# A change to a kernel

A Trainium2 kernel in raw Bass. Each change is traced through the code before it is run; then its result is given, and at the end why.

## The inputs

From the reference program:

~~~python
D_MODEL = 1024
BATCH = 1
SEQ = 512
DEPTH = 2
GRID_W = 64
CTX_LEN = 256
HEAD_DIM = 64
BRANCH_WIDTH = D_MODEL // 2
N_BRANCH = 4
NA_HEADS = BRANCH_WIDTH // HEAD_DIM
NA_KR = 8
NA_KC = 16
SW_HEADS = BRANCH_WIDTH // HEAD_DIM
SW_KV_HEADS = 2
SW_WINDOW = 128
SW_BLOCK = 128
GLA_HEADS = 4
GLA_DK = BRANCH_WIDTH // 2
GLA_DV = BRANCH_WIDTH
GLA_RANK = 16
GLA_TAU = 16.0
GLA_CHUNK = 64
HY_WIDTH = BRANCH_WIDTH
HY_CONV = 3
HY_EMB = 33
HY_FFN = 64
HY_TARGET = 1e-2
HY_FAST_PCT = 0.3
HY_SLOW_PCT = 1.5
ROPE_BASE = 10000.0
EPS = 1e-6
NEG_INF = -1e30
F32 = jnp.float32
IN_WIDTHS = (
    BRANCH_WIDTH, BRANCH_WIDTH, BRANCH_WIDTH, BRANCH_WIDTH,
    BRANCH_WIDTH, SW_KV_HEADS * HEAD_DIM, SW_KV_HEADS * HEAD_DIM, BRANCH_WIDTH,
    GLA_DK, GLA_DK, GLA_DV, GLA_RANK, GLA_RANK, BRANCH_WIDTH,
    3 * HY_WIDTH, BRANCH_WIDTH,
    N_BRANCH * D_MODEL,
)
IN_TOTAL = sum(IN_WIDTHS)
kernel_name = "hybrid_dit_parallel_mixers"
_drawn_inputs = setup_inputs
def setup_inputs(seed: int = 0) -> dict:
    key = jax.random.key(seed)
    ks = jax.random.split(key, 28)
    nrm = lambda k, shape, scale: jax.random.normal(k, shape, jnp.float32) * scale
    d = D_MODEL
    return {
        "x": nrm(ks[0], (BATCH, SEQ, d), 1.0),
        "c": nrm(ks[1], (BATCH, d), 1.0),
        "ctx": nrm(ks[2], (BATCH, CTX_LEN, d), 1.0),
        "c_ctx": nrm(ks[3], (d,), 1.0),
        "norm_w": 1.0 + nrm(ks[4], (DEPTH, d), 0.02),
        "w_mod": nrm(ks[5], (DEPTH, d, 3 * d), d ** -0.5),
        "b_mod": nrm(ks[6], (DEPTH, 3 * d), 0.01),
        "w_in": nrm(ks[7], (DEPTH, d, IN_TOTAL), d ** -0.5),
        "rpb": nrm(ks[8], (DEPTH, NA_HEADS, 2 * NA_KR - 1, 2 * NA_KC - 1), 0.5),
        "sink": nrm(ks[9], (DEPTH, SW_HEADS), 0.5),
        "w_alpha_up": nrm(ks[10], (DEPTH, 2, GLA_RANK, GLA_DK), GLA_RANK ** -0.5),
        "b_alpha": nrm(ks[11], (DEPTH, 2, GLA_DK), 0.1),
        "gla_norm_w": 1.0 + nrm(ks[12], (DEPTH, GLA_DV // GLA_HEADS), 0.02),
        "conv_w": nrm(ks[13], (DEPTH, HY_CONV, 3 * HY_WIDTH), HY_CONV ** -0.5),
        "conv_b": nrm(ks[14], (DEPTH, 3 * HY_WIDTH), 0.01),
        "filt_w1": nrm(ks[15], (DEPTH, HY_EMB, HY_FFN), HY_EMB ** -0.5),
        "filt_b1": nrm(ks[16], (DEPTH, HY_FFN), 0.1),
        "filt_w2": nrm(ks[17], (DEPTH, HY_FFN, HY_FFN), HY_FFN ** -0.5),
        "filt_b2": nrm(ks[18], (DEPTH, HY_FFN), 0.1),
        "filt_w3": nrm(ks[19], (DEPTH, HY_FFN, HY_FFN), HY_FFN ** -0.5),
        "filt_b3": nrm(ks[20], (DEPTH, HY_FFN), 0.1),
        "filt_freq": 1.0 + nrm(ks[21], (DEPTH, HY_FFN), 0.02),
        "filt_wout": nrm(ks[22], (DEPTH, HY_FFN, 2 * HY_WIDTH), HY_FFN ** -0.5),
        "filt_bias": nrm(ks[23], (DEPTH, HY_WIDTH), 0.5),
        "w_branch": nrm(ks[24], (DEPTH, N_BRANCH, BRANCH_WIDTH, d), BRANCH_WIDTH ** -0.5),
        "w_out": nrm(ks[25], (DEPTH, d, d), d ** -0.5),
        "final_norm_w": 1.0 + nrm(ks[26], (d,), 0.02),
    }
def setup_inputs(seed=0):
    import zlib
    import numpy as np
    out = dict(_drawn_inputs(seed))
    spreads = {}
    factors = {'b_mod': 2.842,
     'sink': 8.0,
     'b_alpha': 2.767,
     'gla_norm_w': 7.987,
     'conv_b': 22.799,
     'filt_freq': 8.0,
     'final_norm_w': 8.388,
     'rpb': 5.449}
    for name, (base, spread) in spreads.items():
        noise = np.random.default_rng([zlib.crc32(name.encode()), seed]).standard_normal(out[name].shape)
        drawn = base * np.exp(spread * noise) if base else spread * noise
        out[name] = __import__('jax').numpy.asarray(drawn.astype(out[name].dtype))
    for name, factor in factors.items():
        out[name] = (out[name] * factor).astype(out[name].dtype)
    return out
~~~

## The kernel

This version passes the check below. Parts that the changes do not touch are left out, as marked.

~~~python
import math
from contextlib import ExitStack
import numpy as np
import concourse.bass as bass
from concourse import mybir
F32 = mybir.dt.float32
F32R = mybir.dt.float32r
BF16 = mybir.dt.bfloat16
I32 = mybir.dt.int32
ALU = mybir.AluOpType
ACT = mybir.ActivationFunctionType
AX = mybir.AxisListType.X
D_MODEL, SEQ, CTX, DEPTH = 1024, 512, 256, 2
T = SEQ + CTX
# ... lines 15 to 30 left out
TILES = {
    "D": [("u", i, UH + 128 * i, False) for i in range(12)] + [("gd", i, GH + 128 * i, False) for i in range(4)],
# ... lines 33 to 37 left out
    "B": [("kb", 0, KB, True), ("vb", 0, VB, True)] + [("qb", i, QB, False) for i in range(4)]
         + [("gb", i, GB + 128 * i, False) for i in range(4)],
}
MIXERS = ("D", "C", "A", "B")
BRANCH = {"A": 0, "B": 1, "C": 2, "D": 3}
MOD_TILES = 3 * KT
BRANCH_TILES = 6
MOD_AT = {"start": [(0, m) for m in range(2 * KT)],
          "norm0": [(0, m) for m in range(2 * KT, 2 * KT + 5)],
          "Dc": [(0, m) for m in range(2 * KT + 5, MOD_TILES)] + [(1, m) for m in range(20)],
          "norm1": [(1, m) for m in range(20, MOD_TILES)]}
HYENA_MODS = (MOD_AT["Dc"][:6], MOD_AT["Dc"][15:], [])
FILTER_MODS = MOD_AT["Dc"][6:15]
MOD_PLACES = ("start", "norm0", "Dc", "norm1")
MOD_NO = {lm: n for n, lm in enumerate(lm for p in MOD_PLACES for lm in MOD_AT[p])}
def mods(place):
    return [("mod",) + lm for lm in MOD_AT[place]]
def tile_order():
    order = mods("start")
    for L in range(DEPTH):
        order += mods(f"norm{L}")
        for b in MIXERS:
            for i, ti in enumerate(TILES[b]):
                order.append(("proj", L) + ti[:2])
                if (L, b, i) == (0, "C", 1):
                    order += mods("Dc")
# ... lines 64 to 74 left out
Y_AT = {"D": 0, "C": 3072, "A": 6144, "B": 9216}
KSPEC, FWD, INV, FWD_C, INV_C = 3072, 7168, 9216, 11264, 12288
# ... lines 77 to 82 left out
BQ, BK, BV, BROPE, BTMP = 12288, 15360, 16128, 16896, 17920
VT_AT = {"C": GAT, "A": AP_, "B": BTMP + 3072}
# ... lines 85 to 88 left out
FHF, FHB, FDEC = ZSPEC, ZSPEC + 2048, HV
# ... lines 90 to 93 left out
MOD_COL = {"start": 3 * 512, "norm0": 2 * 512, "Dc": T, "norm1": 6 * 512}
NORM_COL = 4 * 512
VALUES = ("va", "vb", "vg")
# ... lines 97 to 99 left out
def build(nc, wstream, xT, params, zembT, filt_w, filt_wout, decay, dft, dft_c, idft, idft_c,
          bias, rope, rot, alpha_w, masks_f, masks_b, masks_u, x_mid, v_mid, out):
    with ExitStack() as ctx:
# ... lines 103 to 119 left out
        rotm = sb("rotm", [128, 128])
# ... lines 121 to 123 left out
        mod = sb("mod", [128, DEPTH, MOD_TILES, 2])
# ... lines 125 to 129 left out
        pf = ctx.enter_context(nc.psum_tensor("psum", [128, 8 * 512], F32))
        def at(off, *shape):
            n = int(np.prod(shape))
            v = ar[:, off:off + n]
            if len(shape) == 1:
                return v
            names = "abcd"[:len(shape)]
            return v.rearrange(f"p ({' '.join(names)}) -> p {' '.join(names)}",
                               **{k: s for k, s in zip(names, shape)})
# ... lines 139 to 151 left out
        mod_tr = sem("mod_tr")
        mod_done = sem("mod_done")
# ... lines 154 to 157 left out
        v_done = sem("v_done")
# ... lines 159 to 164 left out
        tile_ready = sem("tile_ready")
        drained = [sem("drained0"), sem("drained1")]
# ... lines 167 to 188 left out
        hy_inv = sem("hy_inv")
# ... lines 190 to 215 left out
        rope_in = sem("rope_in")
        rope_rot = sem("rope_rot")
        rope_done = sem("rope_done")
# ... lines 219 to 242 left out
                eng.wait_ge(mg_unit, MG(key[1]) + 4 * key[2] + key[3] + 1)
            else:
                eng.wait_ge(tile_ready, tile_no[key[1:]] + 1)
        def next_split(key, ahead=2):
            n = SPLIT_NO[key] + ahead
            return n if n < len(SPLITS) else None
        def value_no(L, what, i):
            return 9 * L + {"vg": 0, "va": 4, "vb": 8}[what] + i
        def width(L, needed):
            return T if L < DEPTH - 1 or needed else SEQ
        def pair(t):
            return (t % 2) * 1024
# ... lines 255 to 261 stand in the diff
            eng.drain().then_inc(phase_done, 1)
        def barrier(eng, n):
            arrive(eng)
            eng.wait_ge(phase_done, 4 * n)
        def filter_steps(nt):
            return 4 + 3 * nt
        def dec_at(run):
            return at(FWD_C if run == 2 else FDEC, 4, 512)
        def spectrum_pair(nt, i):
            first = i if 2 * i < nt else nt // 2 + i
            return first, first + nt // 2
        def early_parts(eng, L, part):
            for what, i, _, _ in TILES["C"][:2]:
# ... lines 275 to 278 left out
        def units(mixer, L):
            nq = 4 + (2 if L < DEPTH - 1 else 0)
# ... lines 281 to 291 left out
        for L in range(DEPTH):
            for b in ("A", "B"):
# ... lines 294 to 297 left out
        hy_runs = [(0, False), (0, True), (1, False)]
        HYN = {False: dict(nt=4, t0=0, n=SEQ), True: dict(nt=2, t0=4, n=CTX)}
        HYT = [HYN[is_c]["nt"] for _, is_c in hy_runs]
# ... lines 301 to 338 left out
        def _(pool):
# ... lines 340 to 349 left out
            def spectrum_products(L):
# ... lines 351 to 354 left out
                for j in (1, 3):
                    zc, zn, kc, kn = zs[:, j, :], zs[:, 4 + j, :], ks[:, j, :], ks[:, 4 + j, :]
                    for out, a, b, op in ((t1, zn, kn, ALU.mult), (t2, zn, kc, ALU.mult), (zn, zc, kn, ALU.mult),
                                          (zn, zn, t2, ALU.add), (zc, zc, kc, ALU.mult), (zc, zc, t1, ALU.subtract)):
# ... lines 359 to 363 left out
            pool.dma_start(at(FW_C, 192)[0:64, :], filt_w[0]).then_inc(ctx_in, 16)
            pool.dma_start(at(X_AT, KT, T), xT).then_inc(x_in, 16)
            for dst, src in ((rotm[:, :], rot), (ident_b[:, :], masks_b[:, 0:128]),
                             (bmask[:, :, :], masks_b[:, 128:384].rearrange("p (a b) -> p a b", a=2)),
                             (cmask[:, :, :], masks_b[:, 384:384 + 2 * T].rearrange("p (a b) -> p a b", a=2)),
                             (umask[:, :, :], masks_u.rearrange("p (a b) -> p a b", a=2))):
                pool.dma_start(dst, src).then_inc(mask_in, 16)
            for L in range(DEPTH):
                last = L == DEPTH - 1
                if L == 0:
                    barrier(pool, PH(L, "filter"))
                    pool.wait_ge(norm_ps, 1)
# ... lines 376 to 386 stand in the diff
                pool.wait_ge(v_done, value_no(L, "va", 3) + 1)
                pool.dma_start(v_mid[L].rearrange("(t p) c -> p t c", p=128), at(AV, 6, 512)[:, 0:4, :]).then_inc(v_out, 16)
                pool.wait_ge(v_out, 16 * (L + 1))
                rows = v_mid[L].rearrange("(r c) f -> r c f", c=GRID_W)
                for j, c0 in enumerate(NATTEN_COL0):
                    for k in range(2):
                        for r in range(4):
                            pool.dma_start(at(AVB[j], 2, 512)[32 * r:32 * r + 32, k, :],
                                           rows[4 * k + r, c0:c0 + 32, :]).then_inc(vblk_in, 16)
                for j in range(2, 4):
                    pool.wait_ge(at_max, unit0[L, "A"] + 8 * (j - 1))
                    pool.dma_start(at(ABIAS + 2048 * (j % 2), 8, 256), bias[L, j]).then_inc(bias_in[j % 2], 16)
                pool.wait_ge(at_o, unit0[L, "A"] + len(units("A", L)))
                pool.dma_start(at(BROPE, 2, 512), rope).then_inc(rope_in, 16)
                pool.wait_ge(at_y, last_at_y(L, "B"))
# ... lines 402 to 414 left out
        def _(pe):
            def mod_tile(L, m, place):
                key = ("mod", L, m)
                j = MOD_AT[place].index((L, m))
                if j == 0 and MOD_PLACES.index(place) >= 2:
                    pe.wait_ge(mod_done, MOD_PLACES.index(place))
# ... lines 421 to 434 left out
            def split_product(out, w, src, k, first, last):
                pe.matmul(out, w_hi[:, w, k, :], h_hi[:, k, src], start=first, stop=False)
                pe.matmul(out, w_hi[:, w, k, :], h_lo[:, k, src], start=False, stop=False)
                return pe.matmul(out, w_lo[:, w, k, :], h_hi[:, k, src], start=False, stop=last)
            def transpose_values(L, mixer, what, i):
                n = value_no(L, what, i)
                wait_tile(pe, L, what, i)
                if n:
                    pe.wait_ge(v_done, n)
# ... lines 444 to 447 left out
            def project(L, mixer, tiles):
                turned = None
                for n in tiles:
# ... lines 451 to 456 left out
                    for c0, c1 in ((0, SEQ), (SEQ, width(L, need))):
                        if c1 == c0:
                            continue
                        for k in range(KT):
                            if n == 0 and mixer == "D" and c0 == 0:
                                pe.wait_ge(h_ready, 2 * KT * L + k + 1)
                            mm = split_product(pf[:, pair(t) + c0:pair(t) + c1], SPLIT_NO[key] % 2, slice(c0, c1), k,
                                               k == 0, k == KT - 1)
                    mm.then_inc(tile_ready, 1)
                    if mixer == "A" and n == 0:
                        gla_squares(L, 1)
                    if mixer == "A" and n == 1:
                        pe.wait_ge(gl_rd, 4 * (L + 1))
# ... lines 470 to 475 stand in the diff
                        pe.wait_ge(mod_done, MOD_PLACES.index(f"norm{L}") + 1)
                    if (L, mixer) == (1, "D"):
                        filter_step(HYN[False], 2, n)
            def filter_step(c, run, step):
                nt, n = c["nt"], c["n"]
                base_d, base_a = FD(run), FA(run)
                h3, wo = at(FH0, 512)[0:64, :], at(FWO, 1024)[0:64, :]
                if step < 3:
                    k = step
                    ze, w123 = at(FZE_C if run == 1 else FZE, 512 if run != 1 else CTX), at(FW_C if run == 1 else FW, 3, 64)
                    src = (ze[0:33, 0:n], at(FH0, 512)[0:64, 0:n], at(FH1, 512)[0:64, 0:n])[k]
                    w = w123[0:33, 0, :] if k == 0 else w123[0:64, k, :]
# ... lines 488 to 493 left out
                    pe.matmul(pf[0:64, 2048:2048 + n], w, src, start=True, stop=True).then_inc(filt_pe, 1)
# ... lines 495 to 509 left out
                else:
                    i, p = divmod(step - 4 - nt, 2)
                    if (i, p) == (0, 0):
                        pe.wait_ge(filt_dve, base_d + 3 + 2 * nt + 2)
                        pe.wait_ge(*((fwd_in, 16 * (hy_runs[run][0] + 1)) if nt == 4 else (dftc_in, 32)))
# ... lines 515 to 518 left out
                    src = hs if 2 * i < nt else hd
# ... lines 520 to 523 left out
                    for t in range(nt // 2):
                        mm = pe.matmul(pf[:, 512 * (5 + p):512 * (6 + p)], fwd[:, p * nt // 2 + t, 128 * i:128 * i + 128],
                                       src[:, p * nt // 2 + t, :], start=(t == 0), stop=(t == nt // 2 - 1))
# ... lines 527 to 533 left out
            def hyena(run):
                L, is_c = hy_runs[run]
# ... lines 536 to 543 left out
                if not is_c:
                    for j in range(6 if L < DEPTH - 1 else 4):
# ... lines 546 to 553 left out
                    pe.wait_ge(hy_ztok, ZT(L) + (6 if L < DEPTH - 1 else 4))
# ... lines 555 to 564 left out
                for lm in HYENA_MODS[run]:
                    mod_tile(*lm, "Dc")
# ... lines 567 to 569 left out
                for cc in range(4):
# ... lines 571 to 574 left out
                    for p in range(2):
                        for j in range(nt):
                            src = at(KSPEC, 8, 512)[:, j if j < lt else nt + j - lt, f] if p == 0 else \
                                zs[:, lt + j if j < lt else nt + j, f]
                            mm = pe.matmul(pf[:, col + p * n // 2:col + (p + 1) * n // 2], src, inv[:, p * nt + j, :],
                                           start=(j == 0), stop=(j == nt - 1))
                    mm.then_inc(hy_inv, 1)
            def gla_alpha(L, hp, d):
                N = 2 * L + hp
                lr = at(LR, T)
                if (hp, d) == (0, 0):
                    wait_tile(pe, L, "lr", 0)
                    pe.wait_ge(aw_in, 16 * (L + 1))
                    pe.wait_ge(hy_out, 4 * len([r for r in hy_runs if r[0] <= L]))
                elif d == 0:
                    pe.wait_ge(v_done, value_no(L, "vg", 3) + 1)
# ... lines 591 to 613 left out
            def gla(L):
# ... lines 615 to 624 left out
                for hp in range(2):
# ... lines 626 to 656 left out
                        pe.wait_ge(gl_atc, 4 * N + 2 * e + 2)
                        pe.wait_ge(gl_state, 2 * N + 2)
                        for tt in range(nto):
                            o = pf[:, base + 128 * tt:base + 128 * tt + 128]
                            pe.matmul(o, v[:, tt, vc], A[:, e, 0, 128 * tt:128 * tt + 128], start=True, stop=False)
                            pe.matmul(o, v[:, tt, vc], A[:, e, 1, 128 * tt:128 * tt + 128], start=False, stop=False)
                            for p in range(2):
                                for d in range(2):
                                    mm = pe.matmul(o[:, 64 * p:64 * p + 64], S[rows, d, state_slot(d, 2 * tt + p), :],
                                                   E[rows, d, 0, 128 * tt + 64 * p:128 * tt + 64 * p + 64],
                                                   start=False, stop=(p == 1 and d == 1))
                        mm.then_inc(gl_o, 1)
# ... lines 669 to 682 stand in the diff
                v_ = at(AV, 6, 512) if A else at(BV, 6, 128)
                pt_at = APT if A else BTMP + 1280
                us = units(mixer, L)
                u0 = unit0[L, mixer]
                wait_tile(pe, L, "ga" if A else "gb", 3)
                wait_tile(pe, L, "ga" if A else "gb", 2)
                pe.wait_ge(v_done, value_no(L, "va" if A else "vb", 3 if A else 0) + 1)
                if not A:
                    pe.wait_ge(rope_done, 5 * (L + 1))
                    pe.wait_ge(at_y, last_at_y(L, "A"))
                def scores(n):
                    q, i, p = us[n]
# ... lines 695 to 718 left out
                def transposes(n):
                    q, i, p = us[n]
                    P = at((AP_ if A else BTMP) + 640 * p, 640)
                    pe.wait_ge(at_p, u0 + n + 1)
                    if n >= 2:
                        pe.wait_ge(at_ptc[p], (u0 + n) // 2)
                    nb = len(key_blocks(mixer, q))
                    for c in range(min(nb, 4)):
                        mm = pe.transpose(pf[:, 2048 + 512 * p + 128 * c:2048 + 512 * p + 128 * c + 128],
                                          P[:, 128 * c:128 * c + 128], ident[:, :])
                    if nb == 5:
                        pe.wait_ge(at_y, qt0[L, mixer] + turned[0])
                        pe.wait_ge(at_ptc[1 - p], (u0 + n + 1) // 2)
                        mm = pe.transpose(pf[:, 3072:3200], P[:, 512:640], ident[:, :])
                    mm.then_inc(at_pt, 1)
# ... lines 734 to 754 left out
                        for p in range(2):
                            pe.wait_ge(at_ptc[p], (u0 + n) // 2 + 1)
                    turned[0] = q + 1
                    if qt0[L, mixer] + q:
                        pe.wait_ge(at_y, qt0[L, mixer] + q)
                    pe.wait_ge(at_on, qt0[L, mixer] + q + 1)
                    o = at(AO if A else BTMP + 2560, 512)
                    for f in range(4):
                        mm = pe.transpose(pf[:, 3072 + 128 * f:3072 + 128 * f + 128], o[:, 128 * f:128 * f + 128], ident[:, :])
                    mm.then_inc(at_ot, 1)
                scores(0)
                scores(1)
# ... lines 767 to 775 stand in the diff
                        turn(q - 1, n)
                    values(n)
                    values(n + 1)
                turn(us[-1][0])
            def merge(L):
                g0, s0 = POS["gate", L, 0, 0], SPLIT_NO["gate", L, 0, 0]
                last = L == DEPTH - 1
                pe.wait_ge(at_y, last_at_y(L, "B"))
                with pe.Fori(0, KT // 2) as it:
                    for v in range(8):
                        bi = v % 4
                        n = g0 + gate_place(v)
                        nb = g0 + BRANCH_TILES * (v // 4) + (2, 5)[bi // 2]
# ... lines 789 to 791 left out
                        src = y["ABCD"[bi]]
                        for c0, c1 in ((0, SEQ), (SEQ, T)):
                            if last and c0:
                                continue
                            for k in range(4):
                                mm = pe.matmul(pf[:, 2048 * (v % 2) + 1024 + c0:2048 * (v % 2) + 1024 + c1],
                                               slot_br[:, nb % SLOTS, bi % 2, k, :], src[:, k, c0:c1],
# ... lines 799 to 824 left out
            for step in range(filter_steps(4)):
                filter_step(HYN[False], 0, step)
                if step == 0:
                    pe.wait_ge(csil_ready, 1)
                    pe.wait_ge(const_in, 16)
                mod_tile(*MOD_AT["start"][step], "start")
            barrier(pe, PH(0, "filter"))
            for L in range(DEPTH):
                norm(L)
                for lm in MOD_AT[f"norm{L}"]:
                    mod_tile(*lm, f"norm{L}")
                if L == 0:
# ... lines 837 to 856 stand in the diff
            mm = pe.matmul(pf[:, NORM_COL:NORM_COL + SEQ], ones[:, :], at(NSQ_AT[DEPTH][0], T)[:, 0:SEQ], start=True, stop=True)
            mm.then_inc(norm_ps, 1)
        @block.scalar
        def _(act):
            def high_part(n):
                key = SPLITS[n]
                act.wait_ge(ring_full[slot(key)], 16 * turns(key))
                act.activation(w_hi[:, n % 2], slot_tile[:, slot(key)], ACT.Copy).then_inc(split_hi, 1)
            def drain_tile(L, name, i, need, dst, func, scale=1.0, rows=128):
                t = tile_no[L, name, i]
                w = width(L, need)
                act.wait_ge(tile_ready, t + 1)
                src = pf[0:rows, pair(t):pair(t) + w]
                act.activation(dst, src, func, scale=scale).then_inc(drained[t % 2], 1)
            def drain(L, mixer):
                for n, (what, i, _, need) in enumerate(TILES[mixer]):
# ... lines 873 to 888 left out
                    elif what in VALUES:
                        drain_tile(L, what, i, need, at(VT_AT[mixer] + T * (value_no(L, what, i) % 2), T), ACT.Copy)
# ... lines 891 to 900 left out
                    else:
                        off = {"ka": AK, "qb": BQ, "kb": BK, "qg": GQ, "kg": GK}[what]
                        drain_tile(L, what, i, need, at(off + T * i, T)[:, 0:w], ACT.Copy,
                                   scale=HD ** -0.5 if what[0] == "q" else 1.0)
                    if (L, mixer) == (1, "D"):
# ... lines 906 to 913 left out
            def filter_step(c, run, step):
# ... lines 915 to 920 left out
                elif step == 3 + nt:
                    act.wait_ge(filt_dve, bd + 3 + 2 * nt)
                    for j in range(2 * nt):
                        if j >= 2:
                            act.wait_ge(filt_pe, FP(run) + 3 + 2 * nt + j - 1)
                        src = at(FHF if j % 2 == 0 else FHB, 4, 512)[:, j // 2, :]
                        act.activation(at(FABS + 512 * (j % 2), 512), src, ACT.Abs).then_inc(filt_act, 1)
            def square(n, k):
                w = T if n < DEPTH else SEQ
# ... lines 930 to 941 left out
            def hyena(run):
                L, is_c = hy_runs[run]
                c = HYN[is_c]
                if not is_c:
                    for j in range(6 if L < DEPTH - 1 else 4):
# ... lines 947 to 1002 left out
            def attention(L, mixer):
# ... lines 1004 to 1020 left out
                def copies(n):
                    q, i, p = us[n]
                    nb = len(key_blocks(mixer, q))
                    act.wait_ge(at_pt, u0 + n + 1)
                    if n >= 2:
                        act.wait_ge(at_o, u0 + n - 1)
                    PT = at(pt_at + 640 * p, 640)
                    w = 128 * min(nb, 4)
                    ins = act.activation(PT[:, 0:w], pf[:, 2048 + 512 * p:2048 + 512 * p + w], ACT.Copy)
                    if nb == 5:
                        ins = act.activation(PT[:, 512:640], pf[:, 3072:3200], ACT.Copy)
                    ins.then_inc(at_ptc[1], 1)
# ... lines 1033 to 1041 stand in the diff
                        q = us[n][0]
                        act.wait_ge(at_sum, QB(L) + q + 1)
                        act.activation(stat[:, q % 2, 3, :], stat[:, q % 2, 3, :], ACT.Exp).then_inc(at_sink, 1)
            def merge(L):
                w = width(L, False)
                g0, s0 = POS["gate", L, 0, 0], SPLIT_NO["gate", L, 0, 0]
                with act.Fori(0, KT // 2) as it:
                    for v in range(8):
                        act.wait_ge(mg_unit, 8 * it + (MG(L) + v + 1))
                        act.wait_ge(mg_prod, 8 * it + (MG(L) + v + 1))
                        act.activation(at(MGATE + T * (v % 2), T)[:, 0:w], pf[:, 2048 * (v % 2):2048 * (v % 2) + w],
                                       ACT.Sigmoid).then_inc(mg_gate, 1)
# ... lines 1054 to 1070 left out
                filter_step(HYN[False], 0, step)
                if step == 8:
                    act.wait_ge(x_in, 16)
                if step >= 8:
                    square(0, step - 8)
            barrier(act, PH(0, "filter"))
            for L in range(DEPTH):
                norm(L, at(X_AT, KT, T))
                if L == 0:
                    high_part(0)
                    high_part(1)
                drain(L, "D")
# ... lines 1083 to 1095 stand in the diff
                attention(L, "A")
                drain(L, "B")
                attention(L, "B")
                merge(L)
            act.wait_ge(norm_ms, DEPTH + 1)
            act.activation(at(MGATE, SEQ), at(MGATE, SEQ), ACT.Sqrt).then_inc(norm_rt, 1)
        @block.vector
        def _(dve):
            chain = [0]
            def link(ins):
                chain[0] += 1
                ins.then_inc(dve_chain, 1)
                dve.wait_ge(dve_chain, chain[0])
            def filter_step(c, run, step):
# ... lines 1110 to 1113 left out
                if step < 3:
# ... lines 1115 to 1119 left out
                    link(dve.tensor_scalar(t, pf[0:64, 2048:2048 + n], par[0:64, P_B1 + k:P_B1 + k + 1],
                                           par[0:64, P_FREQ:P_FREQ + 1], ALU.add, ALU.mult))
                    link(dve.tensor_scalar(r, t, 1.0 / (2.0 * math.pi), ROUND, ALU.mult, ALU.add))
                    link(dve.tensor_scalar(r, r, ROUND, None, ALU.subtract))
                    link(dve.scalar_tensor_tensor(t, r, -TWO_PI_HI, t, ALU.mult, ALU.add))
                    link(dve.scalar_tensor_tensor(t, r, -TWO_PI_LO, t, ALU.mult, ALU.add))
# ... lines 1126 to 1137 left out
                elif step == 3 + nt:
                    dve.wait_ge(filt_act, ba + 3 + 2 * nt)
                    dve.wait_ge(filt_dve, FD(run) + 3 + 2 * nt)
                    dve.tensor_tensor(dec[:, 0:nt, :], hf[:, 0:nt, :], hb[:, 0:nt, :], ALU.add).then_inc(filt_dve, 1)
                    dve.wait_ge(filt_dve, FD(run) + 3 + 2 * nt + 1)
                    dve.tensor_tensor(hb[:, 0:nt, :], hf[:, 0:nt, :], hb[:, 0:nt, :], ALU.subtract).then_inc(filt_dve, 1)
                else:
# ... lines 1145 to 1160 left out
                    else:
                        dve.tensor_tensor(tmp, pf[:, 3072:3584], rl, ALU.mult).then_inc(filt_dve, 1)
                        dve.wait_ge(filt_dve, done + 1)
                        link(dve.tensor_tensor(ks[:, low, :], tmp, ks[:, high, :], ALU.add))
# ... lines 1165 to 1178 left out
            def mod_products(L, m):
                key, n = ("mod", L, m), MOD_NO[L, m]
                place = [p for p in MOD_PLACES if (L, m) in MOD_AT[p]][0]
                j = MOD_AT[place].index((L, m))
# ... lines 1183 to 1187 left out
            def modulation(place):
                dve.wait_ge(mod_tr, MOD_NO[MOD_AT[place][-1]] + 1)
                for L in range(DEPTH):
                    ms = [m for l, m in MOD_AT[place] if l == L]
                    if ms:
                        c0 = MOD_COL[place] + 128 + 2 * MOD_AT[place].index((L, ms[0]))
                        ins = dve.tensor_copy(mod[:, L, ms[0]:ms[-1] + 1, :],
                                              pf[:, c0:c0 + 2 * len(ms)].rearrange("p (m c) -> p m c", c=2))
                ins.then_inc(mod_done, 1)
                dve.wait_ge(mod_done, MOD_PLACES.index(place) + 1)
            def add_bias(L, m0, m1):
                for c in range(2):
                    link(dve.tensor_tensor(mod[:, L, m0:m1, c], mod[:, L, m0:m1, c], par[:, P_BMOD + m0:P_BMOD + m1], ALU.add))
            def add_square(n, k):
                w = T if n < DEPTH else SEQ
# ... lines 1203 to 1206 left out
                dve.tensor_tensor(total, total, at(NSQ_AT[n][1 + k % 2], T)[:, 0:w], ALU.add).then_inc(norm_sum, 1)
            def norm(L, x):
# ... lines 1209 to 1212 left out
                for c in range(2):
                    link(dve.scalar_tensor_tensor(nscale[:, :, c], mod[:, L, KT:2 * KT, c], 1.0, par[:, P_NORM:P_NORM + KT],
                                                  ALU.add, ALU.mult))
                dve.wait_ge(norm_ps, L + 1)
                link(dve.tensor_scalar(rstd, pf[:, NORM_COL:NORM_COL + T], 1.0 / D_MODEL, EPS, ALU.mult, ALU.add))
# ... lines 1218 to 1229 left out
                for k in range(KT):
                    dve.wait_ge(h_high, 2 * KT * L + k + 1)
                    for c, (c0, c1) in enumerate(((0, SEQ), (SEQ, T))):
                        ins = dve.scalar_tensor_tensor(h_lo[:, k, c0:c1], x[:, k, c0:c1], mod[:, L, k, c:c + 1],
                                                       h_hi[:, k, c0:c1].bitcast(F32), ALU.add, ALU.subtract)
# ... lines 1235 to 1246 left out
            def conv(L, i):
                segs = ((0, SEQ), (SEQ, T))[:2 if L < DEPTH - 1 else 1]
                t = tile_no[L, "u", i]
                dst = (at(HX0, 4, T), at(HZ, 4, T), at(HV, 4, T))[i // 4][:, i % 4, :]
                src = pf[:, pair(t):pair(t) + T]
                dve.wait_ge(conv_ready, 12 * L + i + 1)
                for c0, c1 in segs:
                    ins = dve.scalar_tensor_tensor(dst[:, c0 + 1:c1], src[:, c0:c1 - 1], par[:, P_CW + i:P_CW + i + 1],
                                                   dst[:, c0 + 1:c1], ALU.mult, ALU.add)
                link(ins)
                for c0, c1 in segs:
                    ins = dve.scalar_tensor_tensor(dst[:, c0:c1 - 1], src[:, c0 + 1:c1], par[:, P_CW + 24 + i:P_CW + 25 + i],
                                                   dst[:, c0:c1 - 1], ALU.mult, ALU.add)
                ins.then_inc(drained[t % 2], 1)
            def project(L, mixer):
                tiles = TILES[mixer]
                w = width(L, False)
                def values(what, i):
                    n = value_no(L, what, i)
                    dst = {"vg": at(GV, 6, 512), "va": at(AV, 6, 512), "vb": at(BV, 6, 128)}[what]
                    dve.wait_ge(v_tr, n + 1)
                    dve.tensor_copy(dst[:, :, 128 * i:128 * i + 128], pf[:, 2048:2048 + T].rearrange("p (t f) -> p t f", f=128))\
                        .then_inc(v_done, 1)
                for j, (what, i, _, _) in enumerate(tiles):
# ... lines 1271 to 1281 left out
                    if j and tiles[j - 1][0] in VALUES:
                        values(*tiles[j - 1][:2])
                    if (L, mixer) == (1, "D"):
                        filter_step(HYN[False], 2, j)
                    if mixer == "C":
                        if j in ALPHA_AT:
                            gla_z(L, *ALPHA_AT[j])
                        if j in (4, 5):
                            gla_cum(L, 0, j - 4)
                        if j == 11:
                            dve.memset(at(GAT, 2, 2, T), 0.0)
                            link(dve.memset(at(GS, 2, 12, 128)[:, :, 0, :], 0.0))
# ... lines 1294 to 1299 stand in the diff
                            gla_mean(L, 1, 1)
                        else:
                            (gla_inverse if j < 3 else gla_finish)(L, 1, (j - 1) % 2)
                            if j == 3:
                                gla_finish(L, 1, 1)
            def hyena(run):
                L, is_c = hy_runs[run]
                c = HYN[is_c]
                nt, n, c0 = c["nt"], c["n"], 128 * c["t0"]
                ks, zs = at(KSPEC, 8, 512), at(ZSPEC, 8, 512)
                t1, t2 = at(HTMP, 512), at(HTMP + 512, 512)
                lt = nt // 2
# ... lines 1312 to 1314 left out
                for i in range(nt):
# ... lines 1316 to 1319 left out
                    link(dve.tensor_tensor(zs[:, low, :], odd, zs[:, high, :], ALU.add))
# ... lines 1321 to 1339 left out
                for j in range(0, nt, lt):
# ... lines 1341 to 1346 left out
                    dve.tensor_tensor(zn, zn, t2, ALU.add)
# ... lines 1348 to 1352 left out
                for count, i in enumerate((0, 2, 1, 3) if nt == 4 else (0, 1)):
# ... lines 1354 to 1356 left out
                    ops = (ALU.add, ALU.subtract) if 2 * i < nt else (ALU.subtract, ALU.add)
# ... lines 1358 to 1369 left out
                for cc in range(4):
                    dve.wait_ge(hy_inv, 4 * run + cc + 1)
                    zz, xx, yy = z[:, cc, c0:c0 + n], x0[:, cc, c0:c0 + n], y["D"][:, cc, c0:c0 + n]
                    by_parity = zz.rearrange("f (r p) -> f p r", p=2)
                    dve.scalar_tensor_tensor(by_parity, by_parity, par[:, P_FB + cc:P_FB + cc + 1],
                                             pf[:, 512 * (4 + cc % 2):512 * (4 + cc % 2) + n].rearrange("f (p r) -> f p r", p=2),
                                             ALU.mult, ALU.add)\
# ... lines 1377 to 1380 left out
            def gla_z(L, hp, d):
                dve.wait_ge(gl_alpha, 4 * L + 2 * hp + d + 1)
                dve.tensor_scalar(at(GL + 1536 * d, T), pf[:, 2048:2048 + T],
                                  par[:, P_BA + 2 * d + hp:P_BA + 2 * d + hp + 1], None, ALU.add).then_inc(gl_z, 1)
            def gla_cum(L, hp, d):
# ... lines 1386 to 1389 left out
                if d == 0:
                    dve.tensor_tensor_scan(lb, cmask[:, 0, :], zb, 0.0, ALU.mult, ALU.add).then_inc(gl_cum, 1)
                else:
                    dve.tensor_tensor_scan(lb[:, ::-1], cmask[:, 1, ::-1], zb[:, ::-1], 0.0, ALU.mult, ALU.add)\
# ... lines 1394 to 1411 left out
            def gla_mean(L, hp, e):
                oc, base = width(L, False), 2048 + 1024 * e
                dve.wait_ge(gl_ss, 4 * L + 2 * hp + e + 1)
                dve.tensor_scalar(at(GSQ[e], T)[:, 0:oc], pf[:, base:base + oc], 1.0 / 128, EPS, ALU.mult, ALU.add)\
# ... lines 1416 to 1426 left out
            def gla(L):
# ... lines 1428 to 1432 left out
                for hp in range(2):
# ... lines 1434 to 1437 left out
                    for d in range(2):
                        dve.wait_ge(gl_kv, 2 * N + d + 1)
                        base = 2048 if d == 0 else 0
                        for s in range(11):
                            n = chunk_at(d, s)
                            kv = pf[:, base + 1024 * (n % 2) + 128 * (n // 2):base + 1024 * (n % 2) + 128 * (n // 2) + 128]
                            ins = dve.scalar_tensor_tensor(S[:, d, s + 1, :], S[:, d, s, :], gend[:, d, n:n + 1], kv,
                                                           ALU.mult, ALU.add)
# ... lines 1446 to 1452 left out
                            dve.copy_predicated(A[:, e, d, 0:oc].rearrange("p (t i) -> p t i", i=128),
                                                umask[:, d:d + 1, :].to_broadcast([128, oc // 128, 128]),
                                                pf[:, base:base + oc].rearrange("p (t i) -> p t i", i=128)).then_inc(gl_atc, 1)
                    if hp == 0:
                        gla_cum(L, 1, 0)
                        gla_cum(L, 1, 1)
                        for d in range(2):
                            gla_rest_keys(L, 1, d)
                        for e in range(2):
                            gla_mean(L, 0, e)
                    else:
                        for e in range(2):
# ... lines 1465 to 1481 stand in the diff
                u0 = unit0[L, mixer]
                pt_at = APT if A else BTMP + 1280
                o_at = AO if A else BTMP + 2560
                def maxima(n):
                    q, i, p = us[n]
                    hh = head(mixer, i, p)
                    w = 128 * len(key_blocks(mixer, q))
                    s = pf[:, 1024 * p:1024 * p + w]
                    dve.wait_ge(at_s, u0 + n + 1)
                    if A and q < 4:
                        if i == 0 and p == 0:
                            dve.wait_ge(bias_in[q % 2], 16 * (2 * L + q // 2 + 1))
                        dve.tensor_reduce(rmx[:, 0:1], s[:, 256:512], AX, ALU.max)
                        link(dve.tensor_tensor_reduce(s[:, 0:256], s[:, 0:256], at(ABIAS + 2048 * (q % 2), 8, 256)[:, hh, :],
                                                      1.0, -3e38, ALU.add, ALU.max, rmx[:, 1:2]))
# ... lines 1497 to 1502 left out
                def copies(n):
                    q, i, p = us[n]
                    nb = len(key_blocks(mixer, q))
                    dve.wait_ge(at_pt, u0 + n + 1)
                    if n >= 2:
                        dve.wait_ge(at_o, u0 + n - 1)
                    PT = at(pt_at + 640 * p, 640)
                    w = 128 * min(nb, 4)
                    ins = dve.tensor_copy(PT[:, 0:w], pf[:, 2048 + 512 * p:2048 + 512 * p + w])
                    if nb == 5:
                        ins = dve.tensor_copy(PT[:, 512:640], pf[:, 3072:3200])
                    ins.then_inc(at_ptc[0], 1)
                def finish(q, n):
                    st = stat[:, q % 2, :, :]
                    if not A:
                        dve.tensor_tensor(st[:, 3, :], par[:, P_SINK:P_SINK + 8], st[:, 0, :], ALU.add).then_inc(at_sum, 1)
                        dve.wait_ge(at_sink, QB(L) + q + 1)
                        dve.wait_ge(at_p, u0 + n + 2)
                        link(dve.tensor_tensor(st[:, 1, :], st[:, 1, :], st[:, 3, :], ALU.add))
# ... lines 1522 to 1541 left out
                for n in range(0, len(us), 2):
                    q = us[n][0]
                    copies(n)
# ... lines 1545 to 1552 left out
            def merge(L):
                w = width(L, False)
                last = L == DEPTH - 1
                acc = at(MACC, KT, T)
                g0, s0 = POS["gate", L, 0, 0], SPLIT_NO["gate", L, 0, 0]
                with dve.Fori(0, KT // 2) as it:
                    for v in range(8):
# ... lines 1560 to 1562 left out
                        src = pf[:, 2048 * (v % 2) + 1024:2048 * (v % 2) + 1024 + w]
                        gate = at(MGATE + T * (v % 2), T)[:, 0:w]
                        if v % 4 == 0:
                            dve.tensor_tensor(dst, gate, src, ALU.mult).then_inc(mg_prod, 1)
                        else:
                            dve.tensor_tensor(prod, gate, src, ALU.mult).then_inc(mg_prod, 1)
                            dve.wait_ge(mg_prod, 8 * it + (MG(L) + v + 3))
                            dve.tensor_tensor(dst, dst, prod, ALU.add).then_inc(mg_sum, 1)
# ... lines 1571 to 1581 left out
                for m in range(KT):
# ... lines 1583 to 1586 left out
                    for c, (c0, c1) in enumerate(((0, SEQ), (SEQ, w))):
                        if c1 > c0:
                            ins = dve.scalar_tensor_tensor(x[:, m, c0:c1], pf[:, pair(t) + c0:pair(t) + c1],
                                                           mod[:, L, 2 * KT + m, c:c + 1], x[:, m, c0:c1], ALU.mult, ALU.add)
# ... lines 1591 to 1598 left out
                filter_step(HYN[False], 0, step)
                mod_products(*MOD_AT["start"][step])
                if step > 8:
                    add_square(0, step - 8)
            barrier(dve, PH(0, "filter"))
            for L in range(DEPTH):
                if L:
                    dve.wait_ge(par_in, 16 * L)
                norm(L, at(X_AT, KT, T))
                if L == 0:
                    dve.wait_ge(mask_in, 16 * 5)
                project(L, "D")
# ... lines 1611 to 1617 stand in the diff
                        if step < len(FILTER_MODS):
                            mod_products(*FILTER_MODS[step])
                    hyena(2 * L + 1)
# ... lines 1621 to 1633 stand in the diff
            dve.wait_ge(norm_ps, DEPTH + 1)
            link(dve.tensor_scalar(r, pf[:, NORM_COL:NORM_COL + SEQ], 1.0 / D_MODEL, EPS, ALU.mult, ALU.add))
            dve.reciprocal(r, r).then_inc(norm_ms, 1)
            dve.wait_ge(norm_rt, DEPTH + 1)
            for k in range(KT):
                dve.scalar_tensor_tensor(at(MACC, KT, T)[:, k, 0:SEQ], at(X_AT, KT, T)[:, k, 0:SEQ], par[:, P_FIN + k:P_FIN + k + 1], r,
                                         ALU.mult, ALU.mult).then_inc(res_done, 1)
def weight_stream(w_mod, w_in, w_branch, w_out):
    def tile(w, c0, n=128):
        t = np.zeros((128, KT, 128), np.float32)
        t[:, :, :n] = w[:, c0:c0 + n].reshape(KT, 128, n).transpose(1, 0, 2)
        return t
    start = {(ti[0], ti[1]): ti[2] for b in MIXERS for ti in TILES[b]}
    def weights(kind, L, a, b=None):
# ... lines 1648 to 1659 left out
        if a == "qb":
# ... lines 1661 to 1721 left out
def kernel(**inputs):
# ... lines 1723 to 1748 left out
    fw = np.zeros((DEPTH, 64, 192), np.float32)
    fw[:, :33, 0:64], fw[:, :, 64:128], fw[:, :, 128:192] = a["filt_w1"], a["filt_w2"], a["filt_w3"]
    alpha = np.zeros((DEPTH, 32, 512), np.float32)
    alpha[:, 0:16, 0:256], alpha[:, 16:32, 256:512] = a["w_alpha_up"][:, 0], a["w_alpha_up"][:, 1]
    xT = np.concatenate([a["x"][0], a["ctx"][0]], 0).T.reshape(KT, 128, T).transpose(1, 0, 2)
    arrays = {
        "wstream": weight_stream(a["w_mod"], a["w_in"], a["w_branch"], a["w_out"]),
        "xT": xT,
        "params": np.stack([parameter_table(L, a) for L in range(DEPTH)]),
# ... lines 1758 to 1762 left out
        "bias": np.stack([natten_bias(a["rpb"][L]) for L in range(DEPTH)]),
# ... lines 1764 to 1777 left out
    args.append(nc.dram_tensor("v_mid", [DEPTH, SEQ, 512], F32, kind="Internal").ap())
# ... lines 1779 to 1782 left out
~~~

## The check

Each version is built for the chip and then run in the instruction-level simulator with its race detector on. The run must end, and the outputs must be finite and agree with the reference within bounds. A version can fail by a data race, a semaphore race, a deadlock, NaN or inf, wrong values, a read of memory that it has not written, or a refusal by the build. The simulator fills memory that was never written with NaN and refuses most reads of bytes that still belong to an earlier tile. The race detector takes semaphore waits and drains, with what follows from them, as order. Queue order serves between TensorE's matmuls and transposes, except in the row-tile case below; on another engine it does not order a compute instruction's write after an earlier compute instruction's read, whatever the distance. It also counts as data races, when nothing orders them, two engines on one PSUM bank and 32-partition quadrant, reads included; two matmuls from different row tiles of one tiling mode into one bank and quadrant; and two Pool instructions in which different Q7 cores both read or both write the same 16 partitions, the cores being counted from each operand's start partition. A wait on an engine's compute instruction covers its earlier compute instructions. Most reads of SBUF or PSUM bytes last written under another tensor's name are refused, padding included.

## Change 1, to the kernel above

~~~diff
--- before.py
+++ after.py
@@ -255,7 +255,7 @@
         def wait_tile(eng, L, name, i):
             t = tile_no[L, name, i]
             eng.wait_ge(drained[t % 2], t // 2 + 1)
-        phase_list = [(0, "filter")] + [(L, name) for L in range(DEPTH) for name in ("D", "Dc") if name != "Dc" or L < DEPTH - 1]
+        phase_list = [(0, "filter"), (0, "D")]
         def PH(L, name):
             return phase_list.index((L, name)) + 1
         def arrive(eng):
@@ -376,11 +376,11 @@
                     pool.dma_start(at(FWD_C, 2, 256), dft_c).then_inc(dftc_in, 16)
                     pool.dma_start(at(INV_C, 4, 128), idft_c).then_inc(dftc_in, 16)
                 spectrum_products(L)
-                barrier(pool, PH(L, "D"))
+                if L == 0:
+                    barrier(pool, PH(L, "D"))
                 if not last:
                     pool.dma_start(at(FWO, 1024)[0:64, :], filt_wout[L]).then_inc(filt_in, 16)
                     pool.dma_start(at(FDEC, 4, 512)[:, 0:2, :], decay[:, 4:6, :]).then_inc(dec_in, 16)
-                    barrier(pool, PH(L, "Dc"))
                 pool.wait_ge(gl_fin, 4 * (L + 1))
                 for j in range(2):
                     pool.dma_start(at(ABIAS + 2048 * j, 8, 256), bias[L, j]).then_inc(bias_in[j], 16)
@@ -470,6 +470,8 @@
                     if turned:
                         transpose_values(L, mixer, *turned)
                     turned = (what, i) if what in VALUES else None
+                    if mixer == "B" and n >= 5:
+                        rotary(L, n - 5)
                     if mixer == "C" and n in ALPHA_AT:
                         gla_alpha(L, *ALPHA_AT[n])
                     if (mixer, n) == ("D", 0):
@@ -669,14 +671,14 @@
                     if hp == 0:
                         gla_squares(L, 0)
                         gla_turn(L, 1)
-            def rotary(L):
-                for i in range(5):
-                    wait_tile(pe, L, *(("qb", i) if i < 4 else ("kb", 0)))
-                    if i >= 2:
-                        pe.wait_ge(rope_done, 5 * L + i - 1)
-                    src = at(BQ, 4, T)[:, i, 0:SEQ] if i < 4 else at(BK, T)[:, 0:SEQ]
-                    pe.matmul(pf[:, 512 * (4 + i % 2):512 * (5 + i % 2)], rotm[:, :], src, start=True, stop=True)\
-                        .then_inc(rope_rot, 1)
+            def rotary(L, i):
+                wait_tile(pe, L, *(("qb", i) if i < 4 else ("kb", 0)))
+                if i == 0:
+                    pe.wait_ge(v_done, value_no(L, "vb", 0) + 1)
+                if i >= 2:
+                    pe.wait_ge(rope_done, 5 * L + i - 1)
+                src = at(BQ, 4, T)[:, i, 0:SEQ] if i < 4 else at(BK, T)[:, 0:SEQ]
+                pe.matmul(pf[:, 512 * (4 + i % 2):512 * (5 + i % 2)], rotm[:, :], src, start=True, stop=True).then_inc(rope_rot, 1)
             def attention(L, mixer):
                 A = mixer == "A"
                 q_, k_ = (at(AQ, 4, T), at(AK, 4, T)) if A else (at(BQ, 4, T), at(BK, 1, T))
@@ -767,9 +769,9 @@
                 for n in range(0, len(us), 2):
                     q = us[n][0]
                     transposes(n)
+                    transposes(n + 1)
                     if n + 2 < len(us):
                         scores(n + 2)
-                    transposes(n + 1)
                     if n + 3 < len(us):
                         scores(n + 3)
                     if n % 8 == 0 and q:
@@ -837,20 +839,19 @@
                     pe.wait_ge(mask_in, 16 * 5)
                 project(L, "D", range(16))
                 hyena(2 * L)
-                arrive(pe)
+                if L == 0:
+                    arrive(pe)
                 if L < DEPTH - 1:
                     for step in range(filter_steps(2)):
                         filter_step(HYN[True], 1, step)
                         if step < len(FILTER_MODS):
                             mod_tile(*FILTER_MODS[step], "Dc")
                     hyena(2 * L + 1)
-                    arrive(pe)
                 project(L, "C", range(2, 13))
                 gla(L)
                 project(L, "A", range(16))
                 attention(L, "A")
                 project(L, "B", range(10))
-                rotary(L)
                 attention(L, "B")
                 merge(L)
             pe.wait_ge(norm_sum, (KT - 1) * (DEPTH + 1))
@@ -1033,9 +1034,9 @@
                 exps(0)
                 exps(1)
                 for n in range(0, len(us), 2):
+                    copies(n + 1)
                     if n + 2 < len(us):
                         exps(n + 2)
-                    copies(n + 1)
                     if n + 3 < len(us):
                         exps(n + 3)
                     if mixer == "B" and n % 8 == 6:
@@ -1083,13 +1084,16 @@
                 hyena(2 * L)
                 if L == DEPTH - 1:
                     early_parts(act, L, high_part)
-                barrier(act, PH(L, "D"))
+                else:
+                    barrier(act, PH(L, "D"))
                 if L < DEPTH - 1:
                     for step in range(filter_steps(2)):
                         filter_step(HYN[True], 1, step)
                     hyena(2 * L + 1)
                     early_parts(act, L, high_part)
-                    barrier(act, PH(L, "Dc"))
+                act.wait_ge(hy_inv, 4 * len([r for r in hy_runs if r[0] <= L]))
+                if L == 0:
+                    act.wait_ge(mod_done, MOD_PLACES.index("Dc") + 1)
                 drain(L, "C")
                 gla(L)
                 drain(L, "A")
@@ -1294,6 +1298,8 @@
                         if j in (8, 9):
                             gla_rest_keys(L, 0, j - 8)
                             gla_queries(L, 0, j - 8)
+                    if mixer == "B" and j >= 5:
+                        rotary(L, j - 5)
                     if mixer == "A" and j < 4:
                         if j == 0:
                             gla_mean(L, 1, 0)
@@ -1465,17 +1471,17 @@
                             gla_inverse(L, 0, e)
                         for e in range(2):
                             gla_finish(L, 0, e)
-            def rotary(L):
+            def rotary(L, i):
                 cs = at(BROPE, 2, 512)
                 t = at(BTMP, 512)
-                dve.wait_ge(rope_in, 16 * (L + 1))
-                for i in range(5):
-                    x = at(BQ, 4, T)[:, i, 0:SEQ] if i < 4 else at(BK, T)[:, 0:SEQ]
-                    dve.wait_ge(rope_rot, 5 * L + i + 1)
-                    dve.tensor_tensor(t, pf[:, 512 * (4 + i % 2):512 * (5 + i % 2)], cs[:, 1, :], ALU.mult)
-                    link(dve.tensor_tensor(x, x, cs[:, 0, :], ALU.mult))
-                    dve.tensor_tensor(x, x, t, ALU.add).then_inc(rope_done, 1)
-                    dve.wait_ge(rope_done, 5 * L + i + 1)
+                if i == 0:
+                    dve.wait_ge(rope_in, 16 * (L + 1))
+                x = at(BQ, 4, T)[:, i, 0:SEQ] if i < 4 else at(BK, T)[:, 0:SEQ]
+                dve.wait_ge(rope_rot, 5 * L + i + 1)
+                dve.tensor_tensor(t, pf[:, 512 * (4 + i % 2):512 * (5 + i % 2)], cs[:, 1, :], ALU.mult)
+                link(dve.tensor_tensor(x, x, cs[:, 0, :], ALU.mult))
+                dve.tensor_tensor(x, x, t, ALU.add).then_inc(rope_done, 1)
+                dve.wait_ge(rope_done, 5 * L + i + 1)
             def attention(L, mixer):
                 A = mixer == "A"
                 us = units(mixer, L)
@@ -1611,7 +1617,8 @@
                 hyena(2 * L)
                 if L == DEPTH - 1:
                     early_parts(dve, L, low_part)
-                barrier(dve, PH(L, "D"))
+                else:
+                    barrier(dve, PH(L, "D"))
                 if L < DEPTH - 1:
                     for step in range(filter_steps(2)):
                         filter_step(HYN[True], 1, step)
@@ -1621,13 +1628,11 @@
                     modulation("Dc")
                     add_bias(0, 2 * KT, MOD_TILES)
                     early_parts(dve, L, low_part)
-                    barrier(dve, PH(L, "Dc"))
                 project(L, "C")
                 gla(L)
                 project(L, "A")
                 attention(L, "A")
                 project(L, "B")
-                rotary(L)
                 attention(L, "B")
                 merge(L)
             r = at(MGATE, SEQ)
~~~

### Trace

1. The hunks, in order.
- `phase_list` shrinks to (0,"filter"), (0,"D"); `phase_done` targets 4 and 8.
- Pool: barrier "D" only for L == 0; barrier "Dc" removed ahead of `pool.wait_ge(gl_fin, ...)`.
- PE `project`: `rotary(L, n - 5)` for mixer B, n = 5..9.
- PE `rotary(L, i)`: one matmul into bank 4 + i % 2; new `v_done` wait at i == 0.
- PE attention: `transposes(n + 1)` moves before `scores(n + 2)`; banks 4, 5, 6.
- PE main: `arrive` only for L == 0 after `hyena(0)`; separate `rotary(L)` removed.
- ACT attention: `copies(n + 1)` before `exps(n + 2)`.
- ACT main: barriers (1,"D") and (0,"Dc") removed; waits on `hy_inv` and `mod_done` added before `drain(L, "C")`.
- DVE `project`: `rotary(L, j - 5)` for B; `rotary` split per i; BTMP, BROPE, BQ, BK.
- DVE main: the same two barriers removed.

2. Barrier counts. "filter": four arrivals, target 4. (0,"D"): pool, ACT and DVE use `barrier`, PE uses `arrive`: total 8 = 4·2. No later call of `PH` names a removed phase. Balanced.

3. Rotary on PE, B tiles: 0 kb, 1 vb, 2..5 qb0..3, 6..9 gb0..3. Rotary i is issued after tile i + 5.
- n=5: rotary 0 waits for qb0 (tile 2) drained. n=8: qb3 (tile 5). n=9: kb (tile 0). All earlier tiles, drained by ACT without rotary involvement.
- i=2 at n=7 waits `rope_done` ≥ 5L+1, DVE rotary 0 at j=5, which waits `rope_rot` ≥ 5L+1 from n=5. The DVE body for j (lines 1271 to 1281) is left out; split weights for tile j+2 are prepared by DVE at j at the latest before rotary j−5 or one trip earlier, and PE rotary i needs only DVE trip i+3 while at trip i+5. No cycle shows.
- Banks: projections use `pair(t)` 0..2047 (banks 0 to 3). vb's transposes sit in `pf[:, 2048:2048+T]`, banks 4 and 5, read by DVE `values`; rotary 0 waits `v_done` ≥ 9L+9, and rotary 1 follows it on PE. Bank reuse i → i+2 is closed by `rope_done`, whose instruction comes after the PSUM read.

4. Rotary on DVE. `t = at(BTMP, 512)` = 17920..18432, `cs` 16896..17920, vb staging at BTMP+3072 = 20992 onward: disjoint. `x` is written by ACT's drain, ordered through `wait_tile` on PE then `rope_rot`; PE's read of `x` ends before `rope_rot` rises. gb destinations are left out (lines 873 to 900); their drains now run beside rotary. Also `turn` of A's last query writes bank 6, not 4 or 5.

5. Attention reorder on PE. Order is now T(n), T(n+1), S(n+2), S(n+3), turn, V(n), V(n+1). T(n+1) waits `at_p` ≥ u0+n+2: ACT's exps(n+1), issued in the previous ACT trip, before `copies(n+1)`. ACT `copies(n+1)` waits `at_pt` ≥ u0+n+2 and `at_o` ≥ u0+n (V(n−1), previous PE trip). exps(n+2) waits on scores that come after T(n+1). No cycle.

6. Bank 6 with nb == 5. T(n), p=0 writes 3072:3200; T(n+1) waits `at_ptc[0]` ≥ (u0+n+2)//2, DVE's `copies(n)`. DVE's trip begins with `copies(n)`; the maxima of n+2 appear to follow (lines 1545 to 1552 left out), and the preceding `finish` waits on `at_p` of older units. Since S(n+2) now comes after T(n+1), any DVE wait on it ahead of `copies(n)` would hang; the printed loop puts `copies(n)` first. Closed by that line.

7. P buffers. exps(n+2) overwrites P[p=0], read by T(n). On ACT, `copies(n+1)` now waits `at_pt` ≥ u0+n+2 first, which covers T(n) and T(n+1). The reorder adds order here. Scores S(n+2) overwrite bank pair p read by exps(n); T(n) waited `at_p` ≥ u0+n+1 earlier on PE.

8. Removed barrier (0,"Dc") and (1,"D") on ACT. The barrier ordered ACT's first C drains after all work of PE, DVE and Pool in Hyena. PE never waited there, only arrived. What now orders them:
- `hy_inv` ≥ 8 (L=0) or 12 (L=1): PE's last inverse matmul, which reads KSPEC, zs and inv, and covers earlier PE work.
- `mod_done` ≥ 3 for L=0: `modulation("Dc")` on DVE follows `hyena(1)`, so it covers all DVE Hyena work. It also keeps ACT off bank 1, where `MOD_COL["Dc"]` = 768 plus 128 is read by DVE while ACT reads tile columns 0..768: that is a PSUM same-bank conflict, and this wait closes it.

9. L=1 has no such DVE wait on ACT. After `hy_inv` = 12, DVE still runs cc = 3: it reads banks 4 or 5, reads and writes `z` (HZ), reads `x0` (HX0), writes `y["D"]` at 0..3072. Can ACT's C drains write HZ or HX0 before that? ACT `drain_tile` waits `tile_ready`. Tile 0 of C appears to be "lr": in PE `project`, `gla_alpha(L, 0, 0)` waits `hy_out` ≥ 12, DVE's last `hy_out` increment, and PE tiles after it carry that order to ACT. PE projects `range(2, 13)` here, so tiles 0 and 1 were projected earlier, inside Hyena; they and any tile up to and including `ALPHA_AT`'s first index are drained without `hy_out`. The offsets LR, GQ, GK, HZ, HX0 and `ALPHA_AT` are left out, so overlap cannot be computed. PSUM side: those tiles lie in banks 0 to 3, DVE reads 4 and 5.

10. Removed barriers on DVE. DVE's C work writes GL, GV, GAT and GS, among others. `gla_z` waits `gl_alpha`, from PE after all PE Hyena matmuls. `values` waits `v_tr`. The memsets at j == 11 follow such waits and DVE's own `link` calls. ACT's Hyena work precedes the waits that DVE and PE made on it. Pool's products for L=1 are consumed by DVE, whose results PE's inverse reads. DVE writes after its own last Hyena reads (gla_z into GL) are ordered by DVE's own `link` waits.

11. Removed barriers on Pool. Its next action waits `gl_fin` ≥ 4(L+1), far behind Hyena. The FWO and FDEC loads precede the removed barrier and are unchanged. The barrier's drain is gone, and DMA completion is tracked by `filt_in`, `dec_in`. PE bank 4 use by `gla_alpha` waits `hy_out`.

12. Weighing. No fault is certain from the printed lines. Counts balance, the rotary interleave is closed by `v_done`, `rope_rot` and `rope_done`, the reorder shows no cycle. The riskiest new access is ACT's early C drains in layer 1 beside DVE's last Hyena step; the printed waits there are `act.wait_ge(hy_inv, ...)` and PE's `hy_out` wait in `gla_alpha`, with offsets unseen. A data race there is the possible failure; a pass is the likelier outcome.

Verdict before the run: it passes the check (chance of passing: 60 in 100).

### Result

The version passed the check.

## Why change 1 passed

A near version failed with a data race:

~~~text
PsumBankConflict: PSUM bank conflict (core 0): DVE READ(psum) and the earlier Activation READ(psum) both use PSUM bank 1, partitions 0-31, and nothing orders them: the earlier instruction is Activation instruction #93 and engine DVE is only synchronized with Activation instructions through #90.
Prior Instruction I-10918 : ACT Activation wait:S[tile_ready]>=17 out=[dt.float32@arena_set+6144:[[27904, 32], [1, 768]]] in=[dt.float32@psum_set:[[4096, 32], [1, 768]], 0, 1, 0] func=ActivationFunctionType.Copy  update:S[drained0]++1
Current Instruction I-13310 : DVE TensorCopy wait:S[mod_tr]>=44 out=[dt.float32@mod_set+42:[[96, 128], [1, 6]]] in=[dt.float32@psum_set+896:[[4096, 128], [1, 6]]] 
~~~

From that version to this one:

~~~diff
--- before.py
+++ after.py
@@ -1093,4 +1093,6 @@
                     early_parts(act, L, high_part)
                 act.wait_ge(hy_inv, 4 * len([r for r in hy_runs if r[0] <= L]))
+                if L == 0:
+                    act.wait_ge(mod_done, MOD_PLACES.index("Dc") + 1)
                 drain(L, "C")
                 gla(L)
~~~

The change removed the (0,"Dc") barrier that stood between DVE's `modulation("Dc")` and ACT's `drain(L, "C")`. That barrier had ordered two PSUM readers. ACT drains C tile 16 (`tile_ready>=17`, `pair(16)` = 0) from columns 0..767, banks 0 and 1, on 32 partitions; this is likely the "lr" tile. DVE's copy starts at `MOD_COL["Dc"] + 128` = 896, also bank 1: 6 columns for L = 0, then 40 more, ending at 942.

The rule is in the check and in the Trainium skill, "PSUM — Partial Sum Buffer": two engines on one bank and 32-partition quadrant collide, even when both only read and touch different columns. The message agrees with it.

The near version had only `act.wait_ge(hy_inv, ...)`, which covers PE work and the DVE work PE had waited for, but not DVE's later `modulation("Dc")`. Its message names this pair: I-10918 reading `psum_set` 768 wide into `arena_set+6144`, and I-13310 reading `psum_set+896` into `mod_set+42` (m = 21, times 2), both in bank 1, partitions 0-31.

The added `act.wait_ge(mod_done, MOD_PLACES.index("Dc") + 1)` waits for 3. That increment rides on the last DVE copy of `modulation("Dc")` and covers the earlier copy, so ACT enters bank 1 only afterwards. Layer 1 has no such copy. A chip run: not run.

The trace in hindsight. Step 8 decided it: it named bank 1, column 768 + 128 and the `mod_done` ≥ 3 wait, the very pair in the near version's message. 

Steps 3, 4 and 6 rested on left-out DVE and drain lines; step 6 took the position of the maxima from a partly printed loop. Step 9 guessed tile 0 of C as "lr" (the 32-partition drain of tile 16 fits) and could not compute overlaps for LR, HZ and HX0. The pass settles, for the simulator only, the layer-1 early drains of step 9, the rotary interleave and the attention reorder: no race or hang was found.

To carry over. When a barrier is replaced by point waits, list for each released engine the PSUM banks its next instructions read, and check them against the other engines' pending PSUM reads. Different columns of one bank and quadrant still need an order, such as a semaphore on the other reader's own instruction or, as here for the first copy, on a later compute instruction of its engine.
